# A change to a kernel

A Trainium2 kernel in raw Bass. Each change is traced through the code before it is run; then its result is given, and at the end why.

## The inputs

From the reference program:

~~~python
D_MODEL = 2048
BATCH = 1
SEQ = 256
DEPTH = 1
GRID_W = 64
D_MIX = D_MODEL
NH_A = 4
DH_A = D_MIX // 2 // NH_A
W_A = NH_A * DH_A
NH_B = 8
DH_B = (D_MIX - W_A) // NH_B
W_B = NH_B * DH_B
CHUNK = 64
WIN_ROWS_MAX = 8
WIN_COLS = 16
D_FF = ((8 * D_MODEL // 3 + 255) // 256) * 256
CONV_W = 3
N_MOD = 6
N_GATES = 4 * NH_A
IN_SIZES = (W_A, W_A, W_A, W_A, N_GATES, W_B, W_B, W_B)
IN_COLS = sum(IN_SIZES)
IN_SPLITS = tuple(int(s) for s in np.cumsum(IN_SIZES)[:-1])
EPS = 1e-6
HEAD_DIM = 64
A_Q_HEADS = 16
A_KV_HEADS = 4
A_GROUP = A_Q_HEADS // A_KV_HEADS
WINDOW = 128
B_HEADS = 16
BLOCK = 128
D_FF_2 = ((8 * D_MODEL // 3 + 255) // 256) * 256
A_Q_W = A_Q_HEADS * HEAD_DIM
A_KV_W = A_KV_HEADS * HEAD_DIM
B_W = B_HEADS * HEAD_DIM
IN_SPLITS_2 = (A_Q_W, A_KV_W, A_KV_W, B_W, B_W, B_W, D_MODEL, D_MODEL)
IN_WIDTH = sum(IN_SPLITS_2)
IN_OFFSETS = tuple(int(o) for o in np.cumsum(IN_SPLITS_2)[:-1])
_drawn_inputs = setup_inputs
def setup_inputs(seed=0):
    out = dict(first_inputs(seed))
    for name, value in second_inputs(seed + 1).items():
        if name != "x":
            out[name + "_2"] = value
    return out
def setup_inputs(seed=0):
    import zlib
    import numpy as np
    out = dict(_drawn_inputs(seed))
    spreads = {}
    factors = {'g_norm1': 7.778,
     'g_head_a': 8.0,
     'rpb': 8.0,
     'g_norm2': 7.418,
     'conv_b': 8.0,
     'norm_mix_g_2': 5.243,
     'sink_logits_2': 20.412,
     'norm_ffn_g_2': 4.088,
     'norm_final_g_2': 7.626}
    for name, (base, spread) in spreads.items():
        noise = np.random.default_rng([zlib.crc32(name.encode()), seed]).standard_normal(out[name].shape)
        drawn = base * np.exp(spread * noise) if base else spread * noise
        out[name] = __import__('jax').numpy.asarray(drawn.astype(out[name].dtype))
    for name, factor in factors.items():
        out[name] = (out[name] * factor).astype(out[name].dtype)
    return out
~~~

## The kernel

This version passes the check below. Parts that the changes do not touch are left out, as marked.

~~~python
from contextlib import ExitStack
import concourse.bass as bass
from concourse import mybir
F32 = mybir.dt.float32
F32R = mybir.dt.float32r
I32 = mybir.dt.int32
U16 = mybir.dt.uint16
ALU = mybir.AluOpType
ACT = mybir.ActivationFunctionType
AX_X = mybir.AxisListType.X
P = 128
S = 256
ST = S // P
CW = 512
KB = 2
RING = 4
# ... lines 17 to 20 left out
class Gemm:
# ... lines 22 to 29 left out
    def block(self, i, e, j):
        return self.block0 + e * self.nb + j + i * (2 * self.nb)
    def kt(self, j):
        return self.k0 + (j + self.rot) % self.nb * KB
    def slot(self, e, j):
        return (e * self.nb + j) % RING
# ... lines 36 to 41 left out
    def bank(self, e):
        return (self.chunk0 + e) % 2
    def col(self, i, e):
        return self.col0 + e * self.col_e + i * self.col_i
def walk(eng, chunks, step, cut=0, peel=False):
    step(0, 0, True)
    pairs = (chunks - 1) // 2
# ... lines 49 to 69 left out
def two_blocks(nc, x, c, w_ada, b_ada, g_norm1, w_in, b_gates, g_head_a, rpb, w_out, g_norm2, w_up,
# ... lines 71 to 73 left out
    DT = D // P
# ... lines 75 to 78 left out
    WA = HA * DA
# ... lines 80 to 96 left out
        last = gemms[-1] if gemms else None
# ... lines 98 to 102 left out
    g_in_a0 = gemm(w_in, 3 * WA // CW, kts=HK1)
# ... lines 104 to 118 left out
    def sb(name, shape, dt=F32, scope=ctx):
        return scope.enter_context(nc.sbuf_tensor(name, shape, dt))
    def sem(name):
        return ctx.enter_context(nc.semaphore(name))
    with ctx:
# ... lines 124 to 131 left out
        w_hi = sb("w_hi", [P, RING, KB, CW], F32R)
        w_lo = sb("w_lo", [P, RING, KB, CW], F32R)
        xres = sb("xres", [P, ST, D])
        h_hi = sb("h_hi", [P, DT, S], F32R)
        h_lo = sb("h_lo", [P, DT, S], F32R)
# ... lines 137 to 142 left out
        ones = sb("ones", [P, P])
# ... lines 144 to 146 left out
        mod = sb("mod", [P, 4, DT])
# ... lines 148 to 176 left out
        hf = gate2[:, 0:1024].rearrange("p (b a s) -> p b a s", b=2, a=2)
# ... lines 178 to 241 left out
        gp = [ctx.enter_context(nc.psum_tensor(f"gp{i}", [P, ST, CW], F32)) for i in range(2)]
        tp = ctx.enter_context(nc.psum_tensor("tp", [P, 4, CW], F32))
        raw_landed = [sem(f"raw_landed{i}") for i in range(RING)]
        hi_ready = sem("hi_ready")
        lo_ready = sem("lo_ready")
        block_used = sem("block_used")
# ... lines 248 to 264 left out
        mod_ready = sem("mod_ready")
# ... lines 266 to 268 left out
        const_ready = sem("const_ready")
# ... lines 270 to 285 left out
        xt_ready = sem("xt_ready")
        h_full = sem("h_full")
# ... lines 288 to 290 left out
        h_high = sem("h_high")
# ... lines 292 to 411 left out
        HB_NORM0, HB_ML, HB_NORM1, HB_NORM2 = 0, NP8, NP8 + 4, 2 * NP8 + 4
# ... lines 413 to 434 left out
        SW = carve(7424, 64).rearrange("p (b a n) -> p b a n", b=2, a=4)
# ... lines 436 to 461 left out
        block = ctx.enter_context(nc.Block())
        @block.sync
        def _(sp):
            def load(g, i, e, j):
                b = g.block(i, e, j)
                if not isinstance(b, int) or b >= RING:
                    sp.wait_ge(lo_ready, b - (RING - 1))
# ... lines 469 to 471 left out
            def prime(g):
                for j in range(RING):
                    load(g, 0, 0, j)
# ... lines 475 to 506 left out
            def stream(g, nxt=None, each=None):
                def step(i, e, first):
                    for j in range(g.nb):
                        if not (first and j < RING):
                            load(g, i, e, j)
                        if each:
                            each(i, e, j, first)
                (walk_unrolled if each else walk)(sp, g.chunks, step)
                if nxt:
                    prime(nxt)
# ... lines 517 to 560 left out
        def _(pool):
# ... lines 562 to 571 left out
            nc.gpsimd.memset(ones[:, :], 1.0).then_inc(const_ready, 1)
# ... lines 573 to 582 left out
            nc.gpsimd.affine_select(out=mask_b[:, P:S], in_=mask_b[:, P:S], compare_op=ALU.is_ge, fill=NEG,
                                    base=0, pattern=[[-1, P]], channel_multiplier=1
                                    ).then_inc(const_ready, 1)
# ... lines 586 to 612 left out
            def add_x(g, buf, c_):
                for t in range(ST):
                    pool.wait_ge(drained[t], g.chunk0 + c_ + 1)
                    xs = xres[:, t, c_ * CW:(c_ + 1) * CW]
                    nc.gpsimd.tensor_tensor(xs, xs, buf[:, c_ % 2, t, :], ALU.add).then_inc(x_final, 1)
            pool.wait_ge(mod_ready, 2)
# ... lines 619 to 665 left out
            for h in range(HS):
# ... lines 667 to 669 left out
                nc.gpsimd.tensor_scalar(TB[:, h % 2], ND, slope, None, ALU.mult).then_inc(sw_bias, 1)
# ... lines 671 to 678 left out
            def step_b(i, e, first):
                for t in range(ST):
                    pool.wait_ge(drained[t], g_brb.chunk(i, e) + 1)
                    m = gates2[:, t, bass.ds(g_brb.col(i, e), CW)]
                    nc.gpsimd.tensor_tensor(m, m, gates2[:, t, bass.ds(D + g_brb.col(i, e), CW)],
                                            ALU.add).then_inc(merged, 1)
# ... lines 685 to 689 left out
        @block.scalar
        def _(act):
            link = chain(act_chain, act)
            def split(g, i, e, j):
                b, s = g.block(i, e, j), g.slot(e, j)
                act.wait_ge(raw_landed[s], 16 * (g.turn(i, e, j) + 1))
                if not isinstance(b, int) or b >= RING:
                    act.wait_ge(block_used, b - (RING - 1))
                nc.scalar.copy(w_hi[:, s], raw[:, s]).then_inc(hi_ready, 1)
            def prime(g, js=range(RING)):
                for j in js:
                    split(g, 0, 0, j)
            def stream(g, drain, side=None, each=None, nxt=None, tail=None, unrolled=False, peel=False,
                       ahead=RING):
                def step(i, e, first):
                    for j in range(g.nb):
                        if not (first and j < ahead):
                            split(g, i, e, j)
                        if j == RING - 1 and not first:
                            drain(i if e else i - 1, 1 - e)
                        if each:
                            each(i, e, j, first)
                    if side and not first and e == 0:
                        side(i - 1)
                if unrolled:
                    walk_unrolled(act, g.chunks, step)
                else:
                    walk(act, g.chunks, step, peel=peel)
                if nxt:
                    prime(nxt, range(RING - 1 if tail else RING))
                if tail:
                    chunk_done(g, (g.chunks - 1) // 2, (g.chunks - 1) % 2)
                    tail()
                    prime(nxt, (RING - 1,))
                drain((g.chunks - 1) // 2, (g.chunks - 1) % 2)
            def chunk_done(g, i, e):
                act.wait_ge(block_used, g.done(i, e))
            def drain_proj(g, dst, col0):
                def drain(i, e):
                    chunk_done(g, i, e)
                    nc.scalar.copy(dst[:, 0, bass.ds(col0 + i * 2 * CW + e * CW, CW)], gp[g.bank(e)][:, 0, :]
# ... lines 731 to 740 left out
                    nc.scalar.activation(junk[:, :], xres[:, t, c * CW:(c + 1) * CW], ACT.Square,
                                         accum_out=ssq[:, t, c:c + 1]).then_inc(sq_ready, 1)
            def root(n):
                act.wait_ge(ms_ready, n + 1)
                nc.scalar.activation(stat[:, 4:6], stat[:, 2:4], ACT.Sqrt).then_inc(rms_ready, 1)
            def added(g, c, done0):
                return lambda t: act.wait_ge(x_final, done0 + ST * c + t + 1)
            def drained_to(g, c):
                return lambda t: act.wait_ge(drained[t], g.chunk0 + c + 1)
            def high_affine(kps):
# ... lines 751 to 756 stand in the diff
                        kt = 2 * kp + a
                        last = nc.scalar.activation(hf[:, kp % 2, a], tp[:, kp % 4, a * S:(a + 1) * S],
                                                    ACT.Identity, bias=mod[:, 0, kt:kt + 1],
                                                    scale=mod[:, 1, kt:kt + 1])
                    last.then_inc(h_full, 1)
                    act.wait_ge(h_full, kp + 1)
                    nc.scalar.copy(h_hi[:, 2 * kp:2 * kp + 2, :], hf[:, kp % 2]).then_inc(h_high, 1)
            def high(g, full0, src, shift):
                for kp in range(NP8):
                    if kp == HAND:
                        split(g, 0, 0, RING)
                    act.wait_ge(h_full, full0 + kp + 1)
                    if kp < RAW0:
                        nc.scalar.copy(h_hi[:, 2 * kp:2 * kp + 2, :], src[:, kp % 2]).then_inc(h_high, 1)
# ... lines 771 to 774 left out
                        continue
                    for a in range(2):
                        kt = 2 * kp + a
                        last = nc.scalar.activation(h_hi[:, kt, :], src[:, kp % 2, a], ACT.Identity,
                                                    bias=shift[:, kt:kt + 1])
                    last.then_inc(h_high, 1)
            def high_direct(base, kps, dst, scale=None):
                for kp in kps:
                    act.wait_ge(xt_ready, base + kp + 1)
                    src = tp[:, kp % 4, :].rearrange("p (a s) -> p a s", a=2)
                    if scale is None:
                        last = nc.scalar.copy(dst[:, 2 * kp:2 * kp + 2, :], src)
                    else:
                        for a in range(2):
                            kt = 2 * kp + a
                            last = nc.scalar.activation(dst[:, kt, :], src[:, a], ACT.Identity,
                                                        scale=scale[:, kt:kt + 1])
                    last.then_inc(h_high, 1)
# ... lines 793 to 806 left out
            rows(0, VC["gfin"], g_final)
            rows(1, 0, conv_w[0, 0])
            rows(1, FT, conv_w[0, 1])
            rows(2, 0, conv_w[0, 2])
            rows(2, FT, conv_b[0])
            act.wait_ge(vec_t, 1)
            nc.scalar.copy(vcol[:, 0, :], tp[:, 0, 0:104]).then_inc(vec_ready, 1)
            nc.scalar.copy(vcol[:, 1:3, 0:2 * FT], tp[:, 1:3, 0:2 * FT]).then_inc(vec_ready, 1)
            act.preload_act_table(ACT.Sqrt)
            for c_ in range(4):
                square(0, c_, lambda t: act.wait_ge(x_landed[t], 16))
# ... lines 818 to 828 stand in the diff
                for t in range(ST):
                    c_ = 2 * i + e
                    nc.scalar.copy(first_proj(c_, t), as_proj(c_, gp[g_in_a0.bank(e)][:, t, :])
                                   ).then_inc(drained[t], 1)
            for c_ in range(g_in_a0.chunks):
                for j in range(g_in_a0.nb):
                    if c_:
                        split(g_in_a0, c_ // 2, c_ % 2, j)
                    if c_ and j == 3:
                        drain_half((c_ - 1) // 2, (c_ - 1) % 2)
            prime(g_in_a1, (0, 1))
# ... lines 840 to 842 left out
            prime(g_in_a1, (2,))
            high_affine((6,))
            prime(g_in_a1, (3,))
            drain_half((g_in_a0.chunks - 1) // 2, (g_in_a0.chunks - 1) % 2)
# ... lines 847 to 855 left out
            stream(g_in_a1, no_drain, each=in_a1_each, nxt=g_in_b, unrolled=True)
# ... lines 857 to 863 left out
            def bias(n):
# ... lines 865 to 872 left out
            def mlstm(k):
                if k == 1:
                    act.wait_ge(gt_ready, 1)
                    link(nc.scalar.activation(ga_t[:, 0:2, :], fg, ACT.Abs))
                    link(nc.scalar.activation(ga_t[:, 0:2, :], ga_t[:, 0:2, :], ACT.Exp, scale=-1.0))
                    nc.scalar.activation(ga_t[:, 0:2, :], ga_t[:, 0:2, :], ACT.Ln, bias=1.0).then_inc(gl_ln, 1)
                if k == 4:
                    act.wait_ge(gm_ready, 1)
                    nc.scalar.activation(fg, fg, ACT.Exp, scale=-1.0).then_inc(em_ready, 1)
# ... lines 882 to 886 left out
                if k in BIAS_AT:
                    bias(BIAS_AT.index(k))
# ... lines 889 to 900 left out
                if part == 2:
                    act.wait_ge(ml_arg, h + 1)
                    act.wait_ge(gc_ready, 1)
                    for a, n, t, q in ((0, 256, 0, 0), (256, 128, 1, 0), (384, 128, 0, 2), (512, 256, 1, 2)):
                        nc.scalar.activation(ml_e[:, a:a + n], ml_e[:, a:a + n], ACT.Exp,
                                             bias=gcol[:, t, q, h:h + 1]).then_inc(ml_exp, 1)
# ... lines 907 to 918 left out
            stream(g_in_b, drain_proj(g_in_b, proj, QB0), each=at(g_in_b, mlstm), nxt=g_in_o, unrolled=True)
            def neighbours(k):
# ... lines 921 to 927 left out
                if 0 <= n < HB:
                    act.wait_ge(na_max, n + 1)
                    for t in range(ST):
                        nc.scalar.activation(na_sc[:, n % 2, t], na_sc[:, n % 2, t], ACT.Exp,
                                             bias=nst[:, n % 2, 0, t:t + 1],
# ... lines 933 to 951 left out
            def na_high():
                act.wait_ge(na_stored, HB)
                act.wait_ge(block_used, g_in_o.block0 + HB + 4)
# ... lines 955 to 971 left out
            stream(g_in_o, drain_o, each=at(g_in_o, neighbours), nxt=g_out, unrolled=True)
# ... lines 973 to 998 left out
            def drain_u(i, e):
                if e == 0:
                    chunk_done(g_up, i, e)
                    for t in range(ST):
                        act.wait_ge(drained[t], g_up.chunk(i, e))
                        nc.scalar.copy(u_planes(i, t), bank_planes(g_up.bank(e), t)).then_inc(drained[t], 1)
# ... lines 1005 to 1050 left out
            def scaled_drain(g, dst, rows):
                def drain(i, e):
# ... lines 1053 to 1055 left out
                    nc.scalar.activation(dst[:, 0, bass.ds(i * 2 * CW + e * CW, CW)], gp[g.bank(e)][:, 0, :],
                                         ACT.Identity, scale=rows[:, 0:1]).then_inc(drained[0], 1)
# ... lines 1058 to 1069 left out
            def mixers(k):
# ... lines 1071 to 1075 left out
                if SW0 <= k < SK0:
# ... lines 1077 to 1083 left out
                    if h < HS:
# ... lines 1085 to 1087 left out
                        for t, (a, n) in enumerate(((0, P), (P, S))):
                            nc.scalar.activation(SC[:, h % 2, a:a + n], SC[:, h % 2, a:a + n], ACT.Exp,
                                                 bias=SW[:, h % 2, 1, t:t + 1],
                                                 accum_out=SW[:, h % 2, 2, t:t + 1])
                        nc.scalar.activation(SW[:, h % 2, 3, 0:2], SW[:, h % 2, 1, 0:2], ACT.Exp,
                                             bias=sink[:, h:h + 1]).then_inc(sw_exp, 1)
# ... lines 1094 to 1105 left out
                if SK1 <= k < SK_END:
# ... lines 1107 to 1113 left out
                    if h < HS and h % 2 == 0:
# ... lines 1115 to 1123 left out
                        for u in range(2):
                            nc.scalar.activation(LL[:, u], LL[:, u], ACT.Ln, bias=1.0).then_inc(sk_l, 1)
# ... lines 1126 to 1134 left out
            def mixed_high(kps=range(4, NP8)):
                act.wait_ge(o2_out, HS if kps[-1] >= 4 else HS // 2)
                for kp in kps:
                    nc.scalar.copy(h_hi[:, 2 * kp:2 * kp + 2, :], mixer_out(kp)).then_inc(o2_hi, 1)
            mixers_at = at(g_in2b, mixers)
            def in2b_each(i, e, j, first):
                mixers_at(i, e, j, first)
                if 2 * i + e == g_in2b.chunks - 1 and j >= 4:
                    act.wait_ge(block_used, g_in2b.block(i, e, j - 4) + 1)
                    mixed_high((j - 4,))
            stream(g_in2b, scaled_drain(g_in2b, gates2, rows2), each=in2b_each, nxt=g_bra,
                   tail=mixed_high, unrolled=True)
# ... lines 1147 to 1167 left out
            high_direct(HB_NORM3, (6, 7), h_hi, gain3)
# ... lines 1169 to 1172 left out
            def drain_gate(i, e):
                if e == 0:
                    chunk_done(g_up2, i, e)
                    for t in range(ST):
                        act.wait_ge(drained[t], g_up2.chunk(i, e))
                        act.wait_ge(rows_ready, 2)
                        nc.scalar.activation(ff[:, 0, t, :], gp[g_up2.bank(e)][:, t, :], ACT.Silu,
                                             scale=rstd[:, 4, t:t + 1]).then_inc(drained[t], 1)
# ... lines 1181 to 1196 left out
            stream(g_up2, drain_gate, side=swiglu_side, each=up2_each, nxt=g_down2)
# ... lines 1198 to 1210 left out
            def scaled(t, c0, c1, q):
                xs = xres[:, t, c0:c1]
                nc.scalar.activation(xs, xs, ACT.Identity, scale=rstd[:, 5, t:t + 1]).then_inc(half_out[q], 1)
# ... lines 1214 to 1222 left out
            last_root(0)
            act.wait_ge(final_rstd, 1)
            act.wait_ge(gained, ST * 3)
            scaled(0, 0, D // 2, 0)
            last_square(1)
            last_root(1)
            act.wait_ge(final_rstd, 2)
            scaled(1, 0, D // 2, 2)
            act.wait_ge(half_out[2], 1)
            act.dma_start(out[0, P:S, 0:D // 2], xres[:, 1, 0:D // 2]).then_inc(out_landed, 16)
# ... lines 1233 to 1239 stand in the diff
                    o = gp[g.bank(e)][:, t, :]
# ... lines 1241 to 1259 stand in the diff
                            each(i, e, j, first)
                    if by_rows:
                        pe.wait_ge(lo_ready, g.block(i, e, g.nb - 1) + 1)
                        for t in range(ST):
                            for j in (g.nb - 2, g.nb - 1):
                                for k in range(KB):
                                    last = products(e, j, k, t)
                                if t == 1:
                                    last.then_inc(block_used, 1)
                            if t == 0:
                                last.then_inc(first_rows, 1)
                (walk_unrolled if unrolled else walk)(pe, g.chunks, step)
            def h_pairs(base):
                return lambda j: pe.wait_ge(h_ready, base + j + 1)
            def transpose_x(n, kps, full0):
                pe.wait_ge(diag_ready, ST * (n + 1))
                for kp in kps:
                    if kp >= 4:
                        pe.wait_ge(h_full, full0 + kp - 3)
                    for a in range(2):
                        kt = 2 * kp + a
                        for t in range(ST):
                            last = mm(tp[:, kp % 4, a * S + t * P:a * S + (t + 1) * P],
                                      xres[:, t, kt * P:(kt + 1) * P], diag[:, t, :], start=True, stop=True)
                    last.then_inc(xt_ready, 1)
            def transpose_raw(kps):
                for kp in kps:
                    if kp == 3:
                        pe.wait_ge(rrow_ready, 1)
                    if kp >= 4:
                        pe.wait_ge(h_full, NP8 + kp - 3)
                    for a in range(2):
                        kt = 2 * kp + a
                        for t in range(ST):
                            last = nc.tensor.transpose(tp[:, kp % 4, a * S + t * P:a * S + (t + 1) * P],
                                                       xres[:, t, kt * P:(kt + 1) * P], ident[:, :])
                    last.then_inc(xt_ready, 1)
# ... lines 1297 to 1299 left out
            def transpose_in(base, kps, src, col0, ready=None):
                for kp in kps:
                    if kp >= 4:
                        pe.wait_ge(h_ready, base + kp - 3)
                    for a in range(2):
                        kt = 2 * kp + a
                        for t in range(ST):
                            if ready:
                                ready(t)
                            last = nc.tensor.transpose(tp[:, kp % 4, a * S + t * P:a * S + (t + 1) * P],
                                                       src[:, t, col0 + kt * P:col0 + (kt + 1) * P], ident[:, :])
                    last.then_inc(xt_ready, 1)
            def sum_rows():
                for u in range(2):
                    for m in range(4):
                        last = mm(tp[32 * m:32 * m + 32, 3, :], pick[:, 2 * DT - 1 - u:4 * DT - 1 - u],
# ... lines 1316 to 1323 left out
            def sum_broadcast(src, bank):
                for q in range(4):
                    last = mm(bank(q), ones[:, :], src[:, q * CW:(q + 1) * CW],
# ... lines 1327 to 1330 left out
            def shift_bias(half):
                mm(tp[:, 3, 0:DT].rearrange("p (u k) -> p u k", u=2), brow,
                   ident[0:2 * DT, 0:2 * DT].rearrange("p (u k) -> p u k", u=2)[:, :, half * HK1:(half + 1) * HK1],
                   start=True, stop=False)
            def shift_product(n):
                pe.wait_ge(ada1_landed[n % 4], 16 * (n // 4 + 1))
                for m in range(2):
                    last = mm(gp[1][32 * m:32 * m + 32, 0, :], c_pad[:, n, :],
                              ada1[1][:, n % 4, m * CW:(m + 1) * CW], start=n == 0, stop=n == DT - 1)
                last.then_inc(sh_used, 1)
            def scale_rows(dst, half):
                pe.wait_ge(sc_summed, DT * (half + 1))
                for m in range(2):
                    last = mm(dst[64 + 32 * m:96 + 32 * m], pick[:, 2 * DT - 1:4 * DT - 1],
                              ada_sum[:, half, m * CW:(m + 1) * CW], start=True, stop=True)
                return last
            def shift_rows(dst, half):
                pe.wait_ge(sh_summed, DT * (half + 1) - len(SH_PE))
                for m in range(2):
                    mm(dst[32 * m:32 * m + 32], pick[:, 2 * DT - 1:4 * DT - 1],
                       ada_sum[:, 2 + half, m * CW:(m + 1) * CW], start=True, stop=True)
            def columns(half):
                pe.wait_ge(row_ready, half + 1)
                for q in range(4):
                    last = mm(tp[:, 3, q:q + 13:4], half_rows[:, q * P:(q + 1) * P], ident[:, 0:97:32],
                              start=False, stop=q == 3)
                last.then_inc(mod_sum, 1)
            pe.wait_ge(ident_ready, 1)
            pe.wait_ge(c_landed, 16)
            nc.tensor.transpose(tp[:, 3, 0:DT], vrows[0:DT, 0, :], ident[0:DT, 0:DT]).then_inc(c_t, 1)
            pe.wait_ge(b_landed, 16)
# ... lines 1362 to 1369 stand in the diff
                        last = nc.tensor.transpose(tp[:, m, 0:r], vrows[0:r, m, :], ident[0:r, 0:r])
                    last.then_inc(vec_t, 1)
                if n in (11, 12, 13):
                    pe.wait_ge(vec_ready, 2)
# ... lines 1374 to 1382 stand in the diff
                    transpose_x(0, (4, 5, 6), 0)
                if b == g_in_a0.chunks * g_in_a0.nb - 3:
                    pe.wait_ge(h_full, 4)
                    shift_rows(tp[:, 3, :], 1)
                    scale_rows(tp[:, 3, :], 1).then_inc(row_summed, 1)
                if b == g_in_a0.chunks * g_in_a0.nb - 2:
# ... lines 1389 to 1395 stand in the diff
                    transpose_x(0, (7,), 0)
            stream(g_in_a1, h_hi, h_lo, 0, h_pairs(HB_NORM0 + NP8 // 2), each=in_a1_each, unrolled=True)
            def mlstm(k):
                if k == 0:
                    pe.wait_ge(wg_split, 1)
                    for kt in range(DT):
                        o = tp[:, 0, 0:S]
                        mm(o, wg_hi[:, kt, :], h_hi[:, kt, :], start=kt == 0, stop=False)
                        mm(o, wg_hi[:, kt, :], h_lo[:, kt, :], start=False, stop=False)
                        last = mm(o, wg_lo[:, kt, :], h_hi[:, kt, :], start=False, stop=kt == DT - 1)
# ... lines 1406 to 1430 left out
                if part == 2:
# ... lines 1432 to 1438 left out
                    for n in range(2):
                        mm(tp[:, 2, :], sel_one[:, h, :], m_rows[n][:, :], start=n == 0, stop=n == 1)
                    pe.wait_ge(ml_tq, 2 * h + 2)
                    for t in range(ST):
                        for d in range(2):
                            last = mm(tp[:, 3, t * S:(t + 1) * S], ml_qk[:, 1, d, t * P:(t + 1) * P],
                                      ml_qk[:, 0, d, :], start=d == 0, stop=d == 1)
                    last.then_inc(ml_s, 1)
                if part == 5:
# ... lines 1448 to 1450 left out
                    for (t, q), parts in terms.items():
                        for m, (a, ks) in enumerate(parts):
                            last = mm(tp[:, 2 * t + q, 0:DA + 1], ml_e[:, a:a + P], v1[:, ks, h, :],
                                      start=m == 0, stop=m == len(parts) - 1)
# ... lines 1455 to 1457 left out
            stream(g_in_b, h_hi, h_lo, 0, lambda j: None, each=at(g_in_b, mlstm), unrolled=True)
            def neighbours(k):
# ... lines 1460 to 1475 left out
                if 0 <= n < HB:
# ... lines 1477 to 1479 left out
                    for t in range(ST):
                        last = mm(tp[:, 1, t * S:(t + 1) * S], na_qk[:, n % 2, 0, t * P:(t + 1) * P],
# ... lines 1482 to 1521 left out
            pe.wait_ge(mod_ready, 4)
# ... lines 1523 to 1528 left out
            pe.wait_ge(mod_ready, 5)
# ... lines 1530 to 1545 left out
            def down_each(i, e, j, first):
# ... lines 1547 to 1549 left out
                if first and j == 16:
                    pe.wait_ge(mod_ready, 7)
# ... lines 1552 to 1650 left out
            stream(g_bra, h_hi, h_lo, 0, lambda j: pe.wait_ge(o2_lo, j + 1))
# ... lines 1652 to 1657 left out
            stream(g_brb, h_hi, h_lo, WA // P, lambda j: pe.wait_ge(o2_lo, g_bra.nb + j + 1), each=merge_each)
# ... lines 1659 to 1667 left out
            stream(g_down2, a_hi, a_lo, 0, lambda j: pe.wait_ge(ff_lo, g_up.chunks // 2 + j // 2 + 1),
                   rows_end=True, unrolled=True)
        @block.vector
        def _(dve):
            link = chain(dve_chain, dve)
            V = nc.vector
            def split(g, i, e, j):
                s = g.slot(e, j)
                dve.wait_ge(hi_ready, g.block(i, e, j) + 1)
                V.tensor_tensor(w_lo[:, s], raw[:, s], w_hi[:, s].bitcast(F32), ALU.subtract
                                ).then_inc(lo_ready, 1)
            def prime(g, js=range(RING)):
                for j in js:
                    split(g, 0, 0, j)
            def stream(g, drain, side=None, each=None, before=None, nxt=None, tail=None, early=None,
                       unrolled=False, peel=False, ahead=RING, drain_first=False, hold_last=False):
                def step(i, e, first, extra=False):
                    for j in range(g.nb):
                        if before:
                            before(i, e, j, first)
                        if not (first and j < ahead):
                            split(g, i, e, j)
                        if j == RING - 1 and not first:
                            drain(i if e else i - 1, 1 - e)
                        if each:
                            each(i, e, j, first)
                        if early and (first or extra):
                            early(i, e, j, first)
                    if side and not first and e == 0:
                        side(i - 1)
                if unrolled:
                    walk_unrolled(dve, g.chunks, step)
                else:
                    walk(dve, g.chunks, step, CUT if early else 0, peel)
                if nxt:
                    prime(nxt, range(RING - 2 if hold_last else RING - 1 if tail or drain_first else RING))
                if tail:
                    tail()
                    prime(nxt, (RING - 1,))
                drain((g.chunks - 1) // 2, (g.chunks - 1) % 2)
                if drain_first:
                    prime(nxt, (RING - 1,))
            def chunk_done(g, i, e):
                dve.wait_ge(block_used, g.done(i, e))
# ... lines 1712 to 1719 left out
            def norm_stats(n, meanwhile=None):
                dve.wait_ge(sq_ready, 4 * ST * (n + 1))
                link(V.tensor_reduce(stat[:, 0:2], ssq[:, :, :], AX_X, ALU.add))
                V.tensor_scalar(stat[:, 2:4], stat[:, 0:2], 1.0 / D, EPS, ALU.mult, ALU.add
# ... lines 1724 to 1728 left out
            def make_diag(n):
                for t in range(ST):
                    V.tensor_scalar(diag[:, t, :], ident[:, :], rstd[:, n, t:t + 1], None, ALU.mult
                                    ).then_inc(diag_ready, 1)
            def handover(g, full0, base, buf, scale, shift):
                def low(kp):
                    dve.wait_ge(h_high, base + kp + 1)
                    sl = slice(2 * kp, 2 * kp + 2)
                    if kp < RAW0:
                        V.tensor_tensor(h_lo[:, sl, :], buf[:, kp % 2], h_hi[:, sl, :].bitcast(F32), ALU.subtract
                                        ).then_inc(h_ready, 1)
                        return
                    for a in range(2):
                        kt = 2 * kp + a
                        last = V.scalar_tensor_tensor(h_lo[:, kt, :], buf[:, kp % 2, a], shift[:, kt:kt + 1],
                                                      h_hi[:, kt, :].bitcast(F32), ALU.add, ALU.subtract)
                    last.then_inc(h_ready, 1)
                for kp in range(NP8):
                    if kp == RAW0:
                        dve.wait_ge(rrow_ready, 1)
                    dve.wait_ge(xt_ready, base + kp + 1)
                    if kp >= 2:
                        dve.wait_ge(h_ready, base + kp - 1)
                    for a in range(2):
                        kt = 2 * kp + a
                        o, src = buf[:, kp % 2, a], tp[:, kp % 4, a * S:(a + 1) * S]
                        if kp < RAW0:
                            last = V.tensor_scalar(o, src, scale[:, kt:kt + 1], shift[:, kt:kt + 1],
                                                   ALU.mult, ALU.add)
                        else:
                            last = V.scalar_tensor_tensor(o, src, scale[:, kt:kt + 1], rrow, ALU.mult, ALU.mult)
                    last.then_inc(h_full, 1)
# ... lines 1761 to 1767 left out
            def low_direct(base, kps, hi, lo, scale=None):
                for kp in kps:
                    dve.wait_ge(h_high, base + kp + 1)
                    src = tp[:, kp % 4, :].rearrange("p (a s) -> p a s", a=2)
                    sl = slice(2 * kp, 2 * kp + 2)
                    if scale is None:
                        last = V.tensor_tensor(lo[:, sl, :], src, hi[:, sl, :].bitcast(F32), ALU.subtract)
                    else:
                        for a in range(2):
                            kt = 2 * kp + a
                            last = V.scalar_tensor_tensor(lo[:, kt, :], src[:, a], scale[:, kt:kt + 1],
                                                          hi[:, kt, :].bitcast(F32), ALU.mult, ALU.subtract)
                    last.then_inc(h_ready, 1)
            def mod_columns(which, g):
# ... lines 1782 to 1784 left out
                V.tensor_copy(split4(mod[:, 2 * which, :]), sums[:, 0])
                link(V.scalar_tensor_tensor(split4(mod[:, 2 * which + 1, :]), sums[:, 1], 1.0,
                                            split4(vcol[:, 0, VC[g]:VC[g] + DT]), ALU.add, ALU.mult))
            def add_ada(a, ring, k, dst):
                V.scalar_tensor_tensor(dst, ring, c_act[:, bass.ds(k, 1)], dst, ALU.mult, ALU.add
                                       ).then_inc(ada_summed, 1)
            def weigh(n, which):
# ... lines 1792 to 1797 left out
                if k == 0:
                    ins = V.tensor_scalar(dst, ring, col, None, ALU.mult)
                else:
                    dve.wait_ge(done, before)
                    ins = V.scalar_tensor_tensor(dst, ring, col, dst, ALU.mult, ALU.add)
                ins.then_inc(done, 1)
            def mod_half(half):
                sl = slice(half * HK1, (half + 1) * HK1)
                dve.wait_ge(mod_sum, half + 1)
                V.tensor_copy(mod[:, 0, sl], tp[:, 3, 0:HK1])
                V.scalar_tensor_tensor(mod[:, 1, sl], tp[:, 3, HK1:2 * HK1], 1.0,
                                       vcol[:, 0, VC["g1"] + half * HK1:VC["g1"] + (half + 1) * HK1],
                                       ALU.add, ALU.mult).then_inc(mod_ready, 1)
            def low_half(kp):
                dve.wait_ge(h_high, HB_NORM0 + kp + 1)
                sl = slice(2 * kp, 2 * kp + 2)
                V.tensor_tensor(h_lo[:, sl, :], hf[:, kp % 2], h_hi[:, sl, :].bitcast(F32), ALU.subtract
                                ).then_inc(h_ready, 1)
            dve.wait_ge(silu_ready, 1)
            dve.wait_ge(cpad_clear, 1)
            V.tensor_copy(c_pad[:, :, 0], c_act[:, :]).then_inc(cpad_ready, 1)
            for n in range(DT):
                weigh(n, 1)
                if n == 8:
                    dve.wait_ge(vec_ready, 1)
                    gfin = vcol[:, 0, VC["gfin"]:VC["gfin"] + DT]
                    link(V.tensor_tensor(gfin, gfin, vcol[:, 0, VC["mixg"]:VC["mixg"] + DT], ALU.mult))
                    dve.wait_ge(ident_ready, 1)
                    norm_stats(0)
                    make_diag(0)
# ... lines 1828 to 1840 stand in the diff
                    c_ = b // g_in_a0.nb
                    split(g_in_a0, c_ // 2, c_ % 2, b % g_in_a0.nb)
                for _ in range(halves_adds(b)):
                    weigh(*late.pop(0))
            prime(g_in_a1, (0, 1))
            mod_half(1)
            low_half(4)
            low_half(5)
            prime(g_in_a1, (2,))
            low_half(6)
            prime(g_in_a1, (3,))
# ... lines 1852 to 1872 left out
            def drain_rest(i, e):
                chunk_done(g_in_a1, i, e)
                c_ = 2 * i + e
                for t in range(ST):
                    dve.wait_ge(drained[t], g_in_a1.chunk0 + c_)
                    o = first_proj(c_, t)
                    V.tensor_tensor(o, as_proj(c_, gp[g_in_a1.bank(e)][:, t, :]), o, ALU.add
                                    ).then_inc(drained[t], 1)
            stream(g_in_a1, drain_rest, each=in_a1_each, nxt=g_in_b, unrolled=True)
# ... lines 1882 to 1889 left out
            def mlstm_before(k):
                if k == 1:
# ... lines 1892 to 1895 left out
                    for y in range(4):
                        last = V.tensor_scalar(GTR[:, y, :], GTR[:, y, :], bg[:, y:y + 1], None, ALU.add)
# ... lines 1898 to 1908 left out
            def mlstm_after(k):
                if k == 2:
                    dve.wait_ge(gl_ln, 1)
                    link(V.scalar_tensor_tensor(fg, fg, 0.0, ga_t[:, 0:2, :], ALU.min, ALU.subtract))
                    V.tensor_tensor_scan(bf, GTR[:, 1, :], GTR[:, 1, :], 0.0, ALU.add, ALU.bypass)
                    link(V.tensor_tensor_scan(bb[:, ::-1], GTR[:, 3, ::-1], GTR[:, 3, ::-1], 0.0, ALU.add,
                                              ALU.bypass))
                    link(V.tensor_tensor(ig, ig, ga_t[:, 0:2, :], ALU.subtract))
                if k == 3:
# ... lines 1918 to 1920 left out
                    V.tensor_tensor(fg, ga_t[:, 0:2, :], ga_t[:, 2:4, :], ALU.add).then_inc(gm_ready, 1)
# ... lines 1922 to 1930 left out
                if k >= ML0 and h < HA and part == 2:
                    for m, (a, n, t, t0) in enumerate(((0, S, 0, 0), (S, P, 1, P), (S + P, P, 0, 0),
                                                       (2 * S, S, 1, 0))):
                        dve.wait_ge(ml_exp, 4 * h + m + 1)
                        V.tensor_tensor(ml_e[:, a:a + n], ml_e[:, a:a + n], tp[:, 3, t * S + t0:t * S + t0 + n],
                                        ALU.mult).then_inc(ml_p, 1)
                if k >= ML0 and h < HA and part == 5:
# ... lines 1938 to 1941 left out
                    for t in range(ST):
                        last = V.tensor_scalar(proj[:, t, h * DA:(h + 1) * DA], tp[:, 2 * t, 0:DA],
                                               hcol[:, 0, 2 * t:2 * t + 1], None, ALU.mult)
# ... lines 1945 to 1960 left out
            stream(g_in_b, drain_proj(g_in_b, proj, QB0), each=in_b_each, before=at(g_in_b, mlstm_before),
                   nxt=g_in_o, drain_first=True, unrolled=True)
# ... lines 1963 to 2019 left out
            stream(g_in_o, drain_o, each=in_o_each, before=at(g_in_o, neighbours_before), nxt=g_out,
                   drain_first=True, unrolled=True)
            def drain_gated(g, gate, buf, done0):
                def drain(i, e):
# ... lines 2024 to 2032 left out
                    for t in range(ST):
                        if own and t:
                            chunk_done(g, i, e)
                        V.tensor_tensor(buf[:, e, t, :], gp[g.bank(e)][:, t, :], gate[:, bass.ds(g.col(i, e), CW)],
                                        ALU.mult).then_inc(drained[t], 1)
                        if own:
                            dve.wait_ge(drained[t], g.chunk0 + c_ + 1)
                            xs = xres[:, t, bass.ds(g.col(i, e), CW)]
                            V.tensor_tensor(xs, xs, buf[:, e, t, :], ALU.add).then_inc(x_final, 1)
                return drain
            def spread(dst, b0):
                for b in range(2):
                    V.tensor_copy(dst[:, b * 2 * CW:(b + 1) * 2 * CW],
                                  tp[:, 2 * b:2 * b + 2, :].rearrange("p t n -> p (t n)")).then_inc(mod_ready, 1)
                dve.wait_ge(mod_ready, b0 + 2)
# ... lines 2048 to 2062 left out
            stream(g_out, drain_out, each=out_each, nxt=g_up, unrolled=True, hold_last=True)
# ... lines 2064 to 2067 left out
            V.memset(stat[:, 9:10], 0.0).then_inc(mod_ready, 1)
            handover(g_up, NP8, HB_NORM1, hf_ff, mod[:, 3, :], mod[:, 2, :])
            def drain_g(i, e):
                if e == 1:
                    chunk_done(g_up, i, e)
                    for t in range(ST):
                        dve.wait_ge(drained[t], g_up.chunk(i, e))
                        V.tensor_copy(g_planes(t), bank_planes(g_up.bank(e), t)).then_inc(drained[t], 1)
# ... lines 2076 to 2081 left out
            def conv(i, half):
# ... lines 2083 to 2089 left out
                for f in fs:
                    dve.wait_ge(ff_conv, i * 12 + (n0 + f % 2 + 1))
                    V.scalar_tensor_tensor(g4[:, f, 1:S], gt[:, f, 0:S - 1], col(1, 0, f), g4[:, f, 1:S],
                                           ALU.mult, ALU.add).then_inc(ff_conv, 1)
                for f in fs:
                    dve.wait_ge(ff_conv, i * 12 + (n0 + f % 2 + 3))
                    V.scalar_tensor_tensor(g4[:, f, 0:S - 1], gt[:, f, 1:S], col(2, 0, f), g4[:, f, 0:S - 1],
                                           ALU.mult, ALU.add).then_inc(ff_conv, 1)
# ... lines 2098 to 2110 left out
            def times_u(i):
                dve.wait_ge(ff_act, i + 1)
                V.tensor_tensor(gt, g4, a_raw[:, bass.ds(i * 4, 4), :], ALU.mult).then_inc(ff_mul, 1)
# ... lines 2114 to 2165 left out
            def between(i, e, j, first):
                if first and j == 4:
                    norm_stats(2)
                if first and j in (5, 6):
# ... lines 2170 to 2172 left out
                    V.scalar_tensor_tensor(xres[:, t, :], xres[:, t, :], rstd[:, 2, t:t + 1], gate2[:, :],
                                           ALU.mult, ALU.mult).then_inc(gain_used, 1)
# ... lines 2175 to 2178 left out
            def scaled_drain(g, dst, rows):
                def drain(i, e):
# ... lines 2181 to 2183 left out
                    V.tensor_scalar(dst[:, 1, bass.ds(i * 2 * CW + e * CW, CW)], gp[g.bank(e)][:, 1, :],
                                    rows[:, 1:2], None, ALU.mult).then_inc(drained[1], 1)
# ... lines 2186 to 2257 left out
            def drain_branch(g, col0):
                def drain(i, e):
                    chunk_done(g, i, e)
                    for t in range(ST):
                        dve.wait_ge(sig_ready, i * 2 * ST + (ST * (g.chunk0 - g_bra.chunk0 + e) + t + 1))
                        gate = gates2[:, t, bass.ds(col0 + g.col(i, e), CW)]
                        V.tensor_tensor(gate, gp[g.bank(e)][:, t, :], gate, ALU.mult).then_inc(drained[t], 1)
# ... lines 2265 to 2272 left out
            def drain_add(g):
                def drain(i, e):
                    chunk_done(g, i, e)
                    for t in range(ST):
                        xs = xres[:, t, bass.ds(g.col(i, e), CW)]
                        V.tensor_tensor(xs, gp[g.bank(e)][:, t, :], xs, ALU.add).then_inc(drained[t], 1)
# ... lines 2279 to 2285 left out
            def drain_up(i, e):
                if e == 1:
                    chunk_done(g_up2, i, e)
                    for t in range(ST):
                        dve.wait_ge(drained[t], g_up2.chunk(i, 0) + 1)
                        V.scalar_tensor_tensor(ff[:, 1, t, :], gp[g_up2.bank(e)][:, t, :], rstd[:, 4, t:t + 1],
                                               ff[:, 0, t, :], ALU.mult, ALU.mult).then_inc(drained[t], 1)
# ... lines 2293 to 2310 left out
            stream(g_up2, drain_up, side=swiglu_side, each=up2_each, nxt=g_down2)
            def gain(c_):
                for t in range(ST):
                    dve.wait_ge(sq_ready, 4 * ST * 5 + ST * c_ + t + 1)
                    xs = xres[:, t, c_ * CW:(c_ + 1) * CW]
                    V.tensor_tensor(xs, xs, gate2[:, c_ * CW:(c_ + 1) * CW], ALU.mult).then_inc(gained, 1)
# ... lines 2317 to 2328 left out
            def drain_last(t):
                xs = xres[:, t, 3 * CW:D]
                V.tensor_tensor(xs, gp[g_down2.bank(1)][:, t, :], xs, ALU.add).then_inc(drained[t], 1)
# ... lines 2332 to 2339 left out
            def last_scaled(t):
# ... lines 2341 to 2345 left out
                V.tensor_scalar(xs, xs, rstd[:, 5, t:t + 1], None, ALU.mult).then_inc(half_out[2 * t + 1], 1)
# ... lines 2347 to 2360 left out
            stream(g_down2, drain_down2, each=gain_each, unrolled=True)
# ... lines 2362 to 2382 left out
~~~

## The check

Each version is built for the chip and then run in the instruction-level simulator with its race detector on. The run must end, and the outputs must be finite and agree with the reference within bounds. A version can fail by a data race, a semaphore race, a deadlock, NaN or inf, wrong values, a read of memory that it has not written, or a refusal by the build. The simulator fills memory that was never written with NaN and refuses most reads of bytes that still belong to an earlier tile. The race detector takes semaphore waits and drains, with what follows from them, as order. Queue order serves between TensorE's matmuls and transposes, except in the row-tile case below; on another engine it does not order a compute instruction's write after an earlier compute instruction's read, whatever the distance. It also counts as data races, when nothing orders them, two engines on one PSUM bank and 32-partition quadrant, reads included; two matmuls from different row tiles of one tiling mode into one bank and quadrant; and two Pool instructions in which different Q7 cores both read or both write the same 16 partitions, the cores being counted from each operand's start partition. A wait on an engine's compute instruction covers its earlier compute instructions. Most reads of SBUF or PSUM bytes last written under another tensor's name are refused, padding included.

## Change 1, to the kernel above

~~~diff
--- before.py
+++ after.py
@@ -751,6 +751,15 @@
                 for kp in kps:
                     act.wait_ge(mod_ready, kp // 4 + 1)
                     act.wait_ge(xt_ready, HB_NORM0 + kp + 1)
+                    if kp == 0:
+                        for kt in range(2):
+                            last = nc.scalar.activation(h_hi[:, kt, :], tp[:, 0, kt * S:(kt + 1) * S],
+                                                        ACT.Identity, bias=mod[:, 0, kt:kt + 1],
+                                                        scale=mod[:, 1, kt:kt + 1])
+                        last.then_inc(h_high, 1)
+                        continue
+                    if kp == 1:
+                        act.wait_ge(h_full, 1)
                     if kp >= 2:
                         act.wait_ge(h_ready, HB_NORM0 + kp - 1)
                     for a in range(2):
@@ -818,11 +827,11 @@
             root(0)
             act.wait_ge(row_summed, 1)
             nc.scalar.copy(half_rows, gp[1][:, 0, :]).then_inc(row_ready, 1)
-            prime(g_in_a0, (0, 1))
+            prime(g_in_a0, (0,))
             high_affine((0,))
-            prime(g_in_a0, (2,))
+            prime(g_in_a0, (1,))
             high_affine((1,))
-            prime(g_in_a0, (3,))
+            prime(g_in_a0, (2, 3))
             high_affine((2, 3))
             def drain_half(i, e):
                 chunk_done(g_in_a0, i, e)
@@ -1233,7 +1242,7 @@
         @block.tensor
         def _(pe):
             mm = nc.tensor.matmul
-            def stream(g, hi, lo, kt0, ready, side=None, each=None, unrolled=False, rows_end=False):
+            def stream(g, hi, lo, kt0, ready, side=None, each=None, unrolled=False, rows_end=False, by_part=None):
                 def products(e, j, k, t):
                     s, kt, n = g.slot(e, j), g.kt(j) + k, j * KB + k
                     ps = slice(t * P, (t + 1) * P)
@@ -1241,19 +1250,39 @@
                     mm(o, hi[:, kt0 + kt, ps], w_hi[:, s, k, :], start=n == 0, stop=False)
                     mm(o, hi[:, kt0 + kt, ps], w_lo[:, s, k, :], start=False, stop=False)
                     return mm(o, lo[:, kt0 + kt, ps], w_hi[:, s, k, :], start=False, stop=n == g.kts - 1)
+                def parts(e, j):
+                    s, kt = g.slot(e, j), g.kt(j)
+                    pairs = [(k, t) for k in range(KB) for t in range(ST)]
+                    pe.wait_ge(hi_ready, g.block(0, e, j) + 1)
+                    pe.wait_ge(h_high, by_part + j + 1)
+                    for k, t in pairs:
+                        mm(gp[g.bank(e)][:, t, :], hi[:, kt0 + kt + k, t * P:(t + 1) * P], w_hi[:, s, k, :],
+                           start=j * KB + k == 0, stop=False)
+                    pe.wait_ge(lo_ready, g.block(0, e, j) + 1)
+                    for k, t in pairs:
+                        mm(gp[g.bank(e)][:, t, :], hi[:, kt0 + kt + k, t * P:(t + 1) * P], w_lo[:, s, k, :],
+                           start=False, stop=False)
+                    ready(j)
+                    for k, t in pairs:
+                        last = mm(gp[g.bank(e)][:, t, :], lo[:, kt0 + kt + k, t * P:(t + 1) * P], w_hi[:, s, k, :],
+                                  start=False, stop=False)
+                    last.then_inc(block_used, 1)
                 def step(i, e, first):
                     if not (first and g.chunk0 < 2):
                         for t in range(ST):
                             pe.wait_ge(drained[t], g.chunk(i, e) - 1)
                     by_rows = rows_end and 2 * i + e == g.chunks - 1
                     for j in range(g.nb - 2 if by_rows else g.nb):
-                        pe.wait_ge(lo_ready, g.block(i, e, j) + 1)
-                        if first:
-                            ready(j)
-                        for k in range(KB):
-                            for t in range(ST):
-                                last = products(e, j, k, t)
-                        last.then_inc(block_used, 1)
+                        if by_part is not None and first and j < 2:
+                            parts(e, j)
+                        else:
+                            pe.wait_ge(lo_ready, g.block(i, e, j) + 1)
+                            if first:
+                                ready(j)
+                            for k in range(KB):
+                                for t in range(ST):
+                                    last = products(e, j, k, t)
+                            last.then_inc(block_used, 1)
                         if side and e == 0 and not first and j == 2:
                             side(i - 1)
                         if each:
@@ -1362,8 +1391,14 @@
             pe.wait_ge(silu_ready, 1)
             shift_bias(0)
             pe.wait_ge(cpad_ready, 1)
+            def keep_busy(n):
+                for _ in range(n):
+                    mm(gp[0][:, 0, 0:P], ones[:, :], ones[:, :], start=True, stop=True)
             for n in SH_PE:
                 shift_product(n)
+                if n in (13, 14):
+                    pe.wait_ge(const_ready, 1)
+                    keep_busy(4)
                 if n == 5:
                     pe.wait_ge(vec_landed, 10 * 16)
                     for m, r in enumerate((104, 2 * FT, 2 * FT)):
@@ -1374,9 +1409,12 @@
                     transpose_x(0, (n - 11,), 0)
             pe.wait_ge(const_ready, 1)
             scale_rows(gp[1][:, 0, :], 0).then_inc(row_summed, 1)
+            keep_busy(3)
             columns(0)
+            keep_busy(2)
             pe.wait_ge(mod_ready, 1)
             transpose_x(0, (3,), 0)
+            keep_busy(2)
             def in_a0_each(i, e, j, first):
                 b = (2 * i + e) * g_in_a0.nb + j
                 if b == 5:
@@ -1389,7 +1427,7 @@
                     pe.wait_ge(row_ready, 2)
                     shift_bias(1)
                     columns(1)
-            stream(g_in_a0, h_hi, h_lo, 0, h_pairs(HB_NORM0), each=in_a0_each, unrolled=True)
+            stream(g_in_a0, h_hi, h_lo, 0, h_pairs(HB_NORM0), each=in_a0_each, unrolled=True, by_part=HB_NORM0)
             def in_a1_each(i, e, j, first):
                 if first and j == 0:
                     pe.wait_ge(mod_ready, 2)
@@ -1828,13 +1866,21 @@
                 if n not in SH_PE:
                     weigh(n, 0)
             late = [(q // 2, 1 - q % 2) for q in range(2 * DT, 4 * DT)]
+            mod_half(0)
             prime(g_in_a0, (0,))
-            mod_half(0)
-            prime(g_in_a0, (1,))
+            dve.wait_ge(mod_ready, 1)
+            dve.wait_ge(h_high, HB_NORM0 + 1)
+            for kt in range(2):
+                last = V.tensor_scalar(hf[:, 0, kt], tp[:, 0, kt * S:(kt + 1) * S], mod[:, 1, kt:kt + 1],
+                                       mod[:, 0, kt:kt + 1], ALU.mult, ALU.add)
+            last.then_inc(h_full, 1)
+            dve.wait_ge(h_full, 1)
             for kp in range(4):
                 low_half(kp)
-                if kp in (0, 1):
-                    prime(g_in_a0, (kp + 2,))
+                if kp == 0:
+                    prime(g_in_a0, (1,))
+                if kp == 1:
+                    prime(g_in_a0, (2, 3))
                 weigh(*late.pop(0))
             for b in range(g_in_a0.chunks * g_in_a0.nb):
                 if b >= RING:
~~~

### Trace

1. Hunks in order.
- ACT `high_affine`, kp 0: writes `h_hi[:, 0:2]` straight from `tp` bank 0, increments `h_high`, no `h_full`, no `hf`; kp 1 gains a wait `h_full >= 1`.
- ACT prime order: block 0, kp 0, block 1, kp 1, blocks 2 and 3, kp 2 and 3.
- PE `stream`: `by_part`; `parts` for first chunk, j 0 and 1; waits on `hi_ready`, `h_high`, `lo_ready`, `h_ready`; writes `gp[bank(0)]`.
- PE `keep_busy`: matmuls of `ones` into `gp[0][:, 0, 0:P]`, 4+4+3+2+2.
- PE `g_in_a0` stream with `by_part=HB_NORM0` = 0.
- DVE: `mod_half(0)` ahead of prime 0; DVE writes `hf[:, 0]` from `tp` bank 0, increments `h_full`; primes reordered.

2. Counts. `h_full`: before, ACT gave 1 per kp. Now DVE gives 1 for kp 0; ACT kp 1 gives 2, kp 2 gives 3, kp 3 gives 4. `act.wait_ge(h_full, kp + 1)` still matches. Can `h_full >= 1` be met by ACT's increment? ACT kp 1 waits `h_full >= 1` before the activations that carry its increment, so only DVE's can supply value 1. DVE's `wait_ge(h_full, 1)` is met by the same increment, and the values 2, 3, 4 follow in one chain. `h_high`: kp 0 gives 1 by the activation, kp 1 gives 2; totals unchanged. `hi_ready`, `lo_ready`, `block_used`: one per block, in block order 0, 1, 2, 3 on each engine; `parts` ends with `last.then_inc(block_used, 1)`.

3. `tp` bank 0 (`tp[:, 0]`, 512 fp32, one bank). Are ACT and DVE both on it? ACT reads after `xt_ready >= 1`, then increments `h_high` on the last of two activations, covering both. DVE reads after `dve.wait_ge(h_high, HB_NORM0 + 1)`: ordered, and the PE write is covered through the chain. Next writer of bank 0: `transpose_x(0, (4, 5, 6), 0)`, kp 4 waits `h_full >= 0 + 4 - 3 = 1`, which is now DVE's increment on its last read, itself after ACT's read. Closed. ACT kp 1 reads bank 1, a different bank, and after `h_full >= 1` besides.

4. `mod[:, 0:2, 0:2]`. Written by DVE in `mod_half(0)`, increment on the second instruction. DVE's own pointer-scalar read is guarded by `dve.wait_ge(mod_ready, 1)`, one of the cures that the Trainium skill (VectorE: DVE Perf Modes) names for a same-engine read of a fresh statistic. ACT waits `mod_ready >= kp // 4 + 1 = 1`. Scalars: both fp32 SBUF, one PSUM tensor input; `src * mod[1] + mod[0]` equals ACT's `scale`, `bias`, and the same form stands in `handover`.

5. `hf[:, 0]`, a view of `gate2[:, 0:1024]`. New writer DVE; reader `low_half(0)` after `dve.wait_ge(h_full, 1)`. Next writer ACT kp 2 waits `h_ready >= 0 + 2 - 1 = 1`, the increment of `low_half(0)`. ACT's old read of `hf[:, 0]` for kp 0 is gone. Any earlier users of those `gate2` bytes are in lines left out; DVE's write follows `h_high >= 1`, hence the waits on `mod_ready` and `xt_ready` that ACT took before its old write, so it inherits the order those gave ACT's write.

6. Values of h for kp 0. `h_hi` is ACT's affine rounded to F32R; `h_lo = hf - h_hi` with `hf` from DVE. hi + lo reproduces DVE's fp32 value whatever small difference ACT's fused rounding makes. An activation with F32R output is printed in `high` and `high_direct`, so the operand is legal.

7. `parts`, e = 0, j = 0 and 1. `kt = k0 + (j + rot) % nb * KB`; the old code paired `h_ready >= j + 1` with block j, so block j uses pair kp = j; `h_high >= j + 1` covers `h_hi[:, 2j:2j+2]`. `w_hi[:, s]` after `hi_ready >= block + 1`; `w_lo` after `lo_ready`; `h_lo` after `ready(j)`. Flags: `gp[i]` is `[P, 2, 512]`, t = 0 and t = 1 are separate banks. `start` is true only for j = 0, k = 0, once per bank, first in that bank. `stop` never set: `kts = HK1` = 8 (`mod_half` takes 8 of DT = 16 columns), nb = 4, so n = 7 falls in j = 3, on the old path. Twelve matmuls per block as before, only reordered. `each(i, e, j, first)` still runs after either branch.

8. Deadlock, start sequence. DVE: `mod_half(0)` needs `mod_sum >= 1` from PE `columns(0)`, which needs `row_ready >= 1` from ACT, issued before `prime`. ACT split 0 needs only `raw_landed`. ACT kp 0 needs `mod_ready 1`, `xt_ready 1`. DVE split 0 needs `hi_ready 1`: given. DVE affine needs `h_high 1`: given. ACT split 1, then kp 1 waits `h_full 1`: given by DVE. DVE `low_half(0)`, split 1 (`hi_ready 2`), `weigh`, `low_half(1)` (`h_high 2`), splits 2, 3 (`hi_ready 3, 4`; ACT issues them before kp 2; b < RING if `block0` = 0, and the same splits preceded kp 2 before). ACT kp 2 waits `h_ready 1`, kp 3 waits `h_ready 2` and `xt_ready 4`, from `transpose_x(0, (3,), 0)`, which PE issues before the stream. `low_half(1)` precedes DVE's splits 2, 3. No cycle.

9. `keep_busy` operands. `ones` is written by `nc.gpsimd.memset(ones[:, :], 1.0).then_inc(const_ready, 1)`; it is the first printed increment, and the existing `pe.wait_ge(const_ready, 1)` uses the same value; the new wait at n = 13 precedes every read of `ones`. Pool's early lines wait on nothing printed from PE. fp32 by fp32, K = 128, N = 128, the form `sum_broadcast` has.

10. `keep_busy` target, `gp[0]` bank t = 0. Does another engine touch it before the stream? Printed early PSUM use is `gp[1][:, 0, :]` (shift products, `scale_rows`, ACT's copy to `half_rows`) and `tp`. The first chunk goes to `gp[0]` (chunk0 = 0 fits `first and g.chunk0 < 2`), with `start=True` overwriting all 512 columns, and its drain follows `block_used`. Does `start=True` clear bits of an open group? The Trainium skill (PSUM — Partial Sum Buffer) limits the clear to the bank written; the open groups are in `gp[1]` and `tp` bank 3. Row tiles: `keep_busy` and the stream both use full K = 128 from partition 0, so PE queue order serves. `keep_busy(3)` runs while ACT reads `gp[1]`: another tensor, another bank. All `keep_busy` calls precede the stream's first matmul.

11. `keep_busy(2)` sits between `columns(0)` and `transpose_x(0, (3,), 0)`; the wait `mod_ready >= 1` guarding bank 3 remains in place.

12. Weighing. No printed access is unordered, the counts agree, and no wait cycle appears. The riskiest new access is DVE's read of `tp` bank 0 beside ACT's read and PE's rewrite, closed by `dve.wait_ge(h_high, HB_NORM0 + 1)` and by `pe.wait_ge(h_full, full0 + kp - 3)`. Next is `h_full` with two incrementing engines, closed by `act.wait_ge(h_full, 1)` at kp 1. Early use of `gp[0]` in lines left out remains unseen. The forecast is a pass.

Verdict before the run: it passes the check (chance of passing: 80 in 100).

### Result

The version passed the check. It also gave the right result on a Trainium2 chip.

## Why change 1 passed

A near version failed with a data race:

~~~text
PsumBankConflict: PSUM bank conflict (core 0): DVE READ(tp) and the earlier Activation READ(tp) both use PSUM bank 4, partitions 0-31, and nothing orders them: the earlier instruction is Activation instruction #27 and engine DVE is only synchronized with Activation instructions through #25.
Prior Instruction I-2944 : ACT Activation wait:S[xt_ready]>=1 out=[dt.float32r@h_hi_set:[[4096, 128], [1, 256]]] in=[dt.float32@tp_set:[[2048, 128], [1, 256]], dt.float32@mod_set:[[64, 128], [1, 1]], dt.float32@mod_set+16:[[64, 128], [1, 1]], 0] func=ActivationFunctionType.Identity 
[cut]
~~~

From that version to this one:

~~~diff
--- before.py
+++ after.py
@@ -1868,11 +1868,11 @@
             late = [(q // 2, 1 - q % 2) for q in range(2 * DT, 4 * DT)]
             mod_half(0)
+            prime(g_in_a0, (0,))
             dve.wait_ge(mod_ready, 1)
-            dve.wait_ge(xt_ready, HB_NORM0 + 1)
+            dve.wait_ge(h_high, HB_NORM0 + 1)
             for kt in range(2):
                 last = V.tensor_scalar(hf[:, 0, kt], tp[:, 0, kt * S:(kt + 1) * S], mod[:, 1, kt:kt + 1],
                                        mod[:, 0, kt:kt + 1], ALU.mult, ALU.add)
             last.then_inc(h_full, 1)
-            prime(g_in_a0, (0,))
             dve.wait_ge(h_full, 1)
             for kp in range(4):
~~~

The weak place is `tp[:, 0]`, a single PSUM bank. After the change, two engines read it for kp 0: ACT to write `h_hi`, and DVE to write `hf[:, 0]`. Before the change only ACT read it at this point.

The deciding rule is stated by the check and by the Trainium skill (PSUM — Partial Sum Buffer): two engines on one bank and quadrant collide, reads against reads included. The skill page and the message agree.

The line that keeps it right is `dve.wait_ge(h_high, HB_NORM0 + 1)`. ACT increments `h_high` on the second of its two activations, which covers both reads.

The near version waited `dve.wait_ge(xt_ready, HB_NORM0 + 1)` instead. That orders DVE after PE's write only, and ACT waits on the same `xt_ready >= 1`, so neither reader waited on the other. The message shows this: DVE READ(tp) against Activation READ(tp) on bank 4, which is `tp[:, 0]` if `gp0` and `gp1` take the first four banks. I-2944 writes `h_hi` and is Activation #27, while DVE was synchronized only through #25.

Moving `prime(g_in_a0, (0,))` earlier would not close the conflict alone (not run). Its `hi_ready` wait covers ACT's split of block 0, which precedes `high_affine((0,))`.

PE's rewrite of the bank at kp 4 waits `h_full >= 1`, now DVE's increment after both reads.

The trace in hindsight. Step 3 decided it, naming the `h_high` wait on `tp` bank 0.

Step 9 is false in "the form `sum_broadcast` has": `sum_broadcast` streams `src[:, q * CW:(q + 1) * CW]`, N = 512, while `keep_busy` has N = 128.

Several steps rested on left-out lines: step 5 (earlier users of `gate2`), step 7 (`HK1` = 8, nb = 4, `rot`), step 8 (`block0` = 0), step 9 (the memset of `ones` being the first `const_ready` increment) and step 10 (`chunk0` = 0, early use of `gp[0]`).

The pass settles that no unseen access to `gp[0]` or `gate2` conflicts under the check, and that the build accepts the new operands.

To carry over. When a change gives a PSUM bank a second reading engine, check that one reader waits on the other reader's semaphore, directly or through a chain; both waiting only on the same increment of the PE writer's semaphore leaves them unordered. Check also that the next PE write to that bank waits on the later reader.
